# A change to a kernel

A Trainium2 kernel in Tile. Each change is traced through the code before it is run; then its result is given, and at the end why.

## The inputs

From the reference program:

~~~python
D_MODEL = 2048
BATCH = 1
SEQ = 256
DEPTH = 1
D_FF = 5632
EPS = 1e-6
SSM_WIDTH = 1024
SSM_GROUP = 16
SSM_GROUPS = SSM_WIDTH // SSM_GROUP
SSM_STATE = 64
DT_MIN = 1e-3
DT_MAX = 1e-1
N_HEADS = 16
N_KV = 4
HEADS_PER_KV = N_HEADS // N_KV
HEAD_DIM = 64
CMP_LEN = 32
CMP_STRIDE = 16
CMP_HID = 256
SEL_BLOCK = 64
N_SEL = 16
WINDOW = 512
Q_BLOCK = 128
SEL_FORCE = 1e4
NEG_INF = -1e30
N_BUCKETS = 32
MAX_DIST = 1024
Q_COLS = N_HEADS * HEAD_DIM
KV_COLS = N_KV * HEAD_DIM
NSA_GATE_COLS = 3 * N_HEADS
IN_COLS = SSM_WIDTH + Q_COLS + 6 * KV_COLS + NSA_GATE_COLS + 2 * D_MODEL
kernel_name = "hybrid_s5_nsa_macaron_block"
~~~

The reference program's inputs, by name, type and shape:

~~~text
x: float32 [1, 256, 2048]
ffn1_pre_g: float32 [1, 2048]
ffn1_w_gate: float32 [1, 2048, 5632]
ffn1_w_up: float32 [1, 2048, 5632]
ffn1_w_down: float32 [1, 5632, 2048]
ffn1_post_g: float32 [1, 2048]
mix_pre_g: float32 [1, 2048]
w_in: float32 [1, 2048, 7728]
ssm_a_re: float32 [1, 64, 64]
ssm_a_im: float32 [1, 64, 64]
ssm_log_dt: float32 [1, 64]
ssm_b_re: float32 [1, 64, 64, 16]
ssm_b_im: float32 [1, 64, 64, 16]
ssm_c_re: float32 [1, 64, 16, 64]
ssm_c_im: float32 [1, 64, 16, 64]
ssm_d: float32 [1, 1024]
ssm_glu_w1: float32 [1, 1024, 2048]
ssm_glu_w2: float32 [1, 1024, 2048]
cmp_pos: float32 [1, 32, 64]
cmp_k_w1: float32 [1, 2048, 256]
cmp_k_w2: float32 [1, 256, 64]
cmp_v_w1: float32 [1, 2048, 256]
cmp_v_w2: float32 [1, 256, 64]
nsa_w_o: float32 [1, 1024, 2048]
w_out: float32 [1, 2048, 2048]
mix_post_g: float32 [1, 2048]
ffn2_pre_g: float32 [1, 2048]
ffn2_w_gate: float32 [1, 2048, 5632]
ffn2_w_up: float32 [1, 2048, 5632]
ffn2_w_down: float32 [1, 5632, 2048]
ffn2_post_g: float32 [1, 2048]
rel_bias: float32 [32, 16]
~~~

## The kernel

This version passes the check below. Parts that the changes do not touch are left out, as marked.

~~~python
import math
import numpy as np
import concourse.bass as bass
import concourse.tile as tile
from concourse import bacc, mybir
from concourse.bass_utils import run_bass_kernel_spmd
F32 = mybir.dt.float32
F32R = mybir.dt.float32r
I32 = mybir.dt.int32
AF = mybir.ActivationFunctionType
ALU = mybir.AluOpType
AX = mybir.AxisListType
PSUM = bass.MemoryType.PSUM
DRAM = bass.MemoryType.DRAM
D = 2048
DFF = 5632
NT = 2
KD = D // 128
NBD = D // 512
KF = DFF // 128
NBF = DFF // 512
NQ = 8
EPS = 1e-6
NEG = -1e30
# ... lines 25 to 30 stand in the diff
LN2_LO = -2.12194440e-4
PI2_A = 6.28125
PI2_B = 0.0019350051879882812
PI2_C = 2 * math.pi - PI2_A - PI2_B
GELU_C = math.sqrt(2.0 / math.pi)
BUCKET_STARTS = list(range(16)) + [16, 21, 27, 35, 46, 59, 77, 99, 128, 166, 216, 256]
# ... lines 37 to 81 stand in the diff
    es = ExitStack()
    cp = es.enter_context(tc.tile_pool(name="const", bufs=1))
    st = es.enter_context(tc.tile_pool(name="stage", bufs=4))
    ap_ = es.enter_context(tc.tile_pool(name="act", bufs=1))
    wk = es.enter_context(tc.tile_pool(name="work", bufs=WORK_BUFS))
    dp = es.enter_context(tc.tile_pool(name="scratch", bufs=1, space=DRAM))
    ps = es.enter_context(tc.tile_pool(name="acc", bufs=4, space=PSUM))
    tp = es.enter_context(tc.tile_pool(name="tp", bufs=2, space=PSUM))
    xp = es.enter_context(tc.tile_pool(name="xp", bufs=2, space=PSUM))
    def work(dt=F32):
        return wk.tile([128, 512], dt, name="wk", tag="wk")
    ident = cp.tile([128, 128], F32, name="ident")
    G.memset(ident, 1.0)
    G.affine_select(out=ident, in_=ident, compare_op=ALU.is_equal, fill=0.0, base=0,
# ... lines 96 to 140 stand in the diff
            T.transpose(p[:, k, :], src[:, k * cols:(k + 1) * cols], ident)
        return p
    act_h = act_l = None
    def new_act():
        nonlocal act_h, act_l
        act_h = [ap_.tile([128, KD, 128], F32R, name=f"ah{t}", tag=f"ah{t}") for t in range(NT)]
        act_l = [ap_.tile([128, KD, 128], F32R, name=f"al{t}", tag=f"al{t}") for t in range(NT)]
    def act(t, kk):
        return act_h[t][:, kk, :], act_l[t][:, kk, :]
    def to_act(nat, t, c, gain):
        p = transpose4(nat)
        if gain is None:
            s = slice(4 * c, 4 * c + 4)
            S.activation(act_h[t][:, s, :], p, AF.Copy, scale=0.25)
            V.scalar_tensor_tensor(act_l[t][:, s, :], p, 0.25, act_h[t][:, s, :].bitcast(F32),
                                   op0=ALU.mult, op1=ALU.subtract)
            return
        for k in range(4):
            kk = 4 * c + k
            g = gains[:, gain, kk:kk + 1]
            S.activation(act_h[t][:, kk, :], p[:, k, :], AF.Copy, scale=g)
            V.scalar_tensor_tensor(act_l[t][:, kk, :], p[:, k, :], g, act_h[t][:, kk, :].bitcast(F32),
                                   op0=ALU.mult, op1=ALU.subtract)
    def square_sum(src, dst):
        j = work()
        S.activation(j, src, AF.Square, accum_out=dst)
    def rms_factor(sums, half, nm):
        f = 4.0 if half else 1.0
        s1 = cp.tile([128, 1], F32, name=nm + "s", tag=nm + "s")
        r = cp.tile([128, 1], F32, name=nm, tag=nm)
        V.tensor_reduce(s1, sums, axis=AX.X, op=ALU.add)
        V.tensor_scalar(s1, s1, f / D, f * EPS, op0=ALU.mult, op1=ALU.add)
        G.tensor_tensor(r, s1, mhalf, op=ALU.pow)
        return r
    def stats(nm):
        return [cp.tile([128, 4], F32, name=f"{nm}{t}", tag=f"{nm}{t}") for t in range(NT)]
    class Post:
        def __init__(self, gain_ap, half, resid, dst, nxt, nm):
# ... lines 179 to 245 stand in the diff
    coi2 = cp.tile([128, 2, 32], F32, name="coi2")
    a4r2 = cp.tile([128, 2, 32], F32, name="a4r2")
    a4i2 = cp.tile([128, 2, 32], F32, name="a4i2")
    def s5_params():
        w = work().rearrange("p (a b) -> p a b", b=32)
        w2 = work().rearrange("p (a b) -> p a b", b=32)
# ... lines 252 to 255 left out
        lr, li, ld = w[:, 0, :], w[:, 1, :], w[:, 2, :]
        dt, e1, mag = w[:, 3, :], w[:, 4, :], w[:, 5, :]
        t0, t1, t2, t3 = (w[:, 6 + i, :] for i in range(4))
# ... lines 259 to 288 left out
        S.activation(t2, t3, AF.Sin, scale=0.5)
        tt(t2, t2, t2, op=ALU.mult)
        ts(t2, t2, -2.0, None, op0=ALU.mult)
        tt(nre, mag, t2, op=ALU.mult)
        tt(nre, nre, e1, op=ALU.add)
        tt(nim, mag, t1, op=ALU.mult)
        ts(ar, nre, 1.0, None, op0=ALU.add)
# ... lines 296 to 298 left out
        tt(t1, li, li, op=ALU.mult)
        tt(t0, t0, t1, op=ALU.add)
        V.reciprocal(t0, t0)
        tt(t1, nre, lr, op=ALU.mult)
        tt(t2, nim, li, op=ALU.mult)
        tt(t1, t1, t2, op=ALU.add)
        tt(cor, t1, t0, op=ALU.mult)
        tt(t1, nim, lr, op=ALU.mult)
        tt(t2, nre, li, op=ALU.mult)
        tt(t1, t1, t2, op=ALU.subtract)
# ... lines 309 to 312 left out
        for step in range(2):
            orr = yr if step == 0 else a4r2[:, 0, :]
            oi = yi if step == 0 else a4i2[:, 1, :]
            tt(t0, xr, xr, op=ALU.mult)
            tt(t1, xi, xi, op=ALU.mult)
            tt(t2, xr, xi, op=ALU.mult)
            tt(orr, t0, t1, op=ALU.subtract)
            ts(oi, t2, 2.0, None, op0=ALU.mult)
# ... lines 321 to 326 stand in the diff
        w = work()
        w2 = work()
        nc.scalar.dma_start(w[:16, :32], a["rel_bias"])
        r = w2[:16, :384]
        G.memset(r[:, 256:384], -NEG)
        G.tensor_scalar(r[:, 240:256], w[:16, 16:32], -1.0, None, op0=ALU.mult)
        for b in range(16, 27):
            lo, hi = BUCKET_STARTS[b], BUCKET_STARTS[b + 1]
            G.tensor_scalar(r[:, 256 - hi:256 - lo], w[:16, 31 - b:32 - b].to_broadcast([16, hi - lo]),
                            -1.0, None, op0=ALU.mult)
        nc.scalar.dma_start(rb_one, r)
        nc.scalar.dma_start(rb_dram, rb_one.rearrange("(o h) m -> o (h m)", o=1).to_broadcast([128, 16 * 384]))
# ... lines 339 to 345 stand in the diff
        qT = mp.tile([128, NQ, 256], F32, name="qT")
        kT = mp.tile([128, 2, 2, 256], F32, name="kT")
        vN = mp.tile([128, NT, 512], F32, name="vN")
        kvc = mp.tile([128, 2, 4, 128], F32, name="kvc")
        gates = [mp.tile([128, 48], F32, name=f"gates{t}") for t in range(NT)]
        def tick(kk):
# ... lines 352 to 457 stand in the diff
            for i in range(4):
                for q in range(4):
                    S.activation(ys[32 * q:32 * q + 32, i, :], yp[32 * i:32 * i + 32, 0, 64 * q:64 * q + 64], AF.Copy)
            V.tensor_tensor(yf, yf, yp[:, 1, :], op=ALU.add)
            gelu2(yf, y2)
            oh = yth[:, ct].rearrange("p (n i) -> p i n", i=4)
            ol = ytl[:, ct].rearrange("p (n i) -> p i n", i=4)
            S.activation(oh, ys, AF.Copy, scale=0.5)
            V.scalar_tensor_tensor(ol, ys, 0.5, oh.bitcast(F32), op0=ALU.mult, op1=ALU.subtract)
        def gelu2(y, t):
            S.activation(t, y, AF.Square)
            V.tensor_scalar(t, t, GELU_C * 0.044715, GELU_C, op0=ALU.mult, op1=ALU.add)
            V.tensor_tensor(t, t, y, op=ALU.mult)
            S.activation(t, t, AF.Tanh)
# ... lines 472 to 479 stand in the diff
        for t in range(NT):
            p = transpose4(natural(acc, t))
# ... lines 482 to 488 stand in the diff
            for hf in range(2):
                for par in range(2):
                    for w in range(2):
                        S.activation(kvc[64 * par:64 * par + 64, w, hf::2, 64 * t:64 * t + 64],
                                     p[64 * hf:64 * hf + 64, w, :, :, par], AF.Copy)
        for b in range(2):
            acc = block(act, KD, tick=tick)
            for t in range(NT):
# ... lines 497 to 511 stand in the diff
        otl = npl.tile([128, NQ, 256], F32R, name="otl")
        tb = npl.tile([128, 16, 256], F32, name="tb")
        nc.scalar.dma_start(tb, bass.AP(tensor=rb_dram.tensor, offset=rb_dram.offset + 127,
                                        ap=[[16 * 384 - 1, 128], [384, 16], [1, 256]]))
        t31 = npl.tile([128, 1], F32, name="t31")
        G.memset(t31, 1.0)
        G.affine_select(out=t31, in_=t31, compare_op=ALU.is_ge, fill=0.0, base=-31,
                        pattern=[[0, 1]], channel_multiplier=1)
        pos = npl.tile([128, 16], F32, name="pos")
        nc.scalar.dma_start(pos, a["cmp_pos"])
        w2c = npl.tile([128, 2, 2, 64], F32, name="w2c")
        nc.scalar.dma_start(w2c, a["cmp_w2"])
        hid = npl.tile([128, 2, 2, 4, 32], F32, name="hid")
        G.memset(hid, 0.0)
# ... lines 526 to 547 stand in the diff
            for m in range(2):
                V.tensor_scalar(hid[:, w, m, :, 0:15], y[:, m], 0.5, None, op0=ALU.mult)
            if w == 0:
                kp = xp.tile([128, 2, 16], F32, name="xp", tag="xp")
                for hf in range(2):
# ... lines 553 to 556 left out
            else:
                vp = xp.tile([128, 64], F32, name="xp", tag="xp")
                for m in range(2):
                    T.matmul(vp, hid[:, 1, m].rearrange("p g i -> p (g i)"), w2c[:, 1, m, :],
                             start=m == 0, stop=m == 1)
                V.tensor_copy(vcN, vp)
# ... lines 563 to 569 stand in the diff
            for hf in range(2):
                hs = slice(64 * hf, 64 * hf + 64)
                sp = xp.tile([128, 8, 16], F32, name="xp", tag="xp")
                for j in range(4):
                    for aa in range(2):
                        T.matmul(sp[:, 2 * j + aa, :], qT[hs, 4 * aa + j, t * 128:(t + 1) * 128],
                                 kcT[hs, aa, :], start=True, stop=True)
# ... lines 577 to 583 stand in the diff
            V.tensor_reduce(sm_, pc, axis=AX.X, op=ALU.add)
            V.reciprocal(sm_, sm_)
            V.tensor_tensor(sm_, sm_, gates[t][:, 0:16], op=ALU.mult)
            if t == 0:
                V.tensor_scalar(sm_, sm_, t31, None, op0=ALU.mult)
            V.tensor_tensor(pc, pc, sm_.unsqueeze(2).to_broadcast([128, 16, ni]), op=ALU.mult)
            p = transpose4(pw)
            S.activation(pcT[t], p, AF.Copy)
        pieces = {}
        def probs(pr, t, hf):
            aa, j = pr // 4, pr % 4
            hd = 4 * j + 2 * aa + hf
            nk = 128 * (t + 1)
# ... lines 597 to 603 stand in the diff
            for b in range(2):
                V.tensor_tensor_reduce(out=P[:, b, :nk], in0=sp[:, b, :nk], in1=tb[:, hd, off:off + nk],
                                       op0=ALU.add, op1=ALU.min, scale=1.0, scalar=3e38,
                                       accum_out=sx[:, b:b + 1])
                S.activation(P[:, b, :nk], P[:, b, :nk], AF.Exp, scale=-1.0, bias=sx[:, b:b + 1],
                             accum_out=sx[:, 2 + b:3 + b])
            V.reciprocal(sx[:, 2:4], sx[:, 2:4])
# ... lines 611 to 630 stand in the diff
                        T.matmul(op[hs], vN[:, kb, 256 * b + 64 * g:256 * b + 64 * g + 64], pt[:, b, kb, :],
                                 start=b == 0 and kb == 0, stop=False, tile_position=(0, 64 * hf))
                T.matmul(op[hs], vcN[32 * g:32 * g + 32, :], pcT[t][32 * g:32 * g + 32, j, :],
                         start=False, stop=True, tile_position=(32 * g, 64 * hf))
            cs = slice(t * 128, (t + 1) * 128)
            S.activation(oth[:, pr, cs], op, AF.Copy)
# ... lines 637 to 641 left out
        for pr in range(NQ):
# ... lines 643 to 646 left out
        for nb in range(NBD):
            for ab in range(2):
                acc = block(act, KD, tick=tick)
                for t in range(NT):
                    w = work()
                    S.activation(w, acc[t], AF.Tanh, scale=rh[t])
                    nc.sync.dma_start(sig_dram[ab * 256 + t * 128:ab * 256 + (t + 1) * 128,
                                               nb * 512:(nb + 1) * 512], w)
        pump(len(background))
        new_act()
        def ylhs(t, kk):
            return yth[:, kk, t * 128:(t + 1) * 128], ytl[:, kk, t * 128:(t + 1) * 128]
        def olhs(t, kk):
            return oth[:, kk, t * 128:(t + 1) * 128], otl[:, kk, t * 128:(t + 1) * 128]
        pend = []
        def tick2(kk):
            if kk == 4 and pend:
                pend.pop()()
        for nb in range(NBD):
            sg = {}
# ... lines 667 to 681 left out
            zo = block(olhs, 8)
            for t in range(NT):
                V.scalar_tensor_tensor(sg[1, t], sg[1, t], 1.0, zo[t], op0=ALU.add, op1=ALU.mult)
                V.scalar_tensor_tensor(w2[t], sg[1, t], 2.0, w2[t], op0=ALU.mult, op1=ALU.add)
            def fin(nb=nb, w2=w2):
                for t in range(NT):
# ... lines 688 to 721 stand in the diff
    w = w.reshape(k // (128 * group), group, 128, n // 512, 512)
    return np.ascontiguousarray(w.transpose(3, 0, 2, 1, 4)).reshape(-1, 128, group * 512)
def _merge(parts, nb):
    parts = [p.reshape(nb, -1, 128, 1024) for p in parts]
    return np.ascontiguousarray(np.concatenate(parts, axis=1)).reshape(-1, 128, 1024)
# ... lines 727 to 732 left out
def layout(i):
# ... lines 734 to 745 left out
    ssm, q, kc, vc, ks, vs, kw, vw, gn, ga, gb = (w[:, cut[j]:cut[j + 1]] for j in range(11))
# ... lines 747 to 751 left out
    d["w_in"] = _tiles(np.concatenate([ssm, ks, kw, vs, vw, kc, vc, q] + gg, axis=1))
# ... lines 753 to 756 left out
    d["w_mix"] = _merge([_tiles(f["ssm_glu_w2"]), _tiles(f["ssm_glu_w1"]), _tiles(wo)], NBD)
    d["w_out"] = _tiles(f["w_out"])
    st = lambda v: v.reshape(32, 2, 64).transpose(1, 2, 0).reshape(128, 32)
# ... lines 760 to 784 left out
~~~

## The check

Each version is built for the chip and then run in the instruction-level simulator with its race detector on. The run must end, and the outputs must be finite and agree with the reference within bounds. A version can fail by a data race, a semaphore race, a deadlock, NaN or inf, wrong values, a read of memory that it has not written, or a refusal by the build. The simulator fills memory that was never written with NaN and refuses most reads of bytes that still belong to an earlier tile. Tile gives a tile its slot at its first write; tiles of one tag take their slots in the order in which the code first writes them, while other ready work may be reordered; a deadlock over slots is found when the kernel is built.

## Change 1, to the kernel above

~~~diff
--- before.py
+++ after.py
@@ -25,6 +25,7 @@
 RAW_BUFS = 4
 SPLIT_BUFS = 4
 AHEAD = 2
+SCAN_ENGINE = lambda nc: nc.gpsimd
 WORK_BUFS = 12
 MAGIC = 12582912.0
 LN2_HI = 0.693359375
@@ -37,45 +38,49 @@
 class Stream:
     def __init__(self, tc, pool, items):
         self.nc = tc.nc
-        self.tc = tc
         self.pool = pool
         self.items = items
         self.raw = {}
         self.parts = {}
+        self.alloc = {}
         self.pos = 0
-        for i in range(min(RAW_BUFS, len(items))):
-            self._load(i)
-    def _load(self, i):
-        if i >= len(self.items) or i in self.raw:
-            return
-        ap, k, c = self.items[i]
-        t = self.pool.tile([128, 1024], F32, name="raw", tag="raw", bufs=RAW_BUFS)
-        self.nc.sync.dma_start(t[:, : k * c], ap)
-        self.raw[i] = t[:, : k * c].rearrange("p (k c) -> p k c", k=k)
-    def _split(self, i):
-        if i >= len(self.items) or i in self.parts:
-            return
+        self.loaded = 0
+        self.split = 0
+    def load(self, n):
+        while self.loaded < min(self.split + RAW_BUFS, n, len(self.items)):
+            ap, k, c, _ = self.items[self.loaded]
+            t = self.pool.tile([128, 1024], F32, name="raw", tag="raw", bufs=RAW_BUFS)
+            self.nc.sync.dma_start(t[:, : k * c], ap)
+            self.raw[self.loaded] = t[:, : k * c].rearrange("p (k c) -> p k c", k=k)
+            self.loaded += 1
+    def _split(self):
         nc = self.nc
-        ap, k, c = self.items[i]
-        r = self.raw[i]
-        h = self.pool.tile([128, 1024], F32R, name="hi", tag="hi", bufs=SPLIT_BUFS)
-        l = self.pool.tile([128, 1024], F32R, name="lo", tag="lo", bufs=SPLIT_BUFS)
-        h = h[:, : k * c].rearrange("p (k c) -> p k c", k=k)
-        l = l[:, : k * c].rearrange("p (k c) -> p k c", k=k)
+        i = self.split
+        ap, k, c, group = self.items[i]
+        if group is None:
+            hl = [self.pool.tile([128, 1024], F32R, name=n, tag=n, bufs=SPLIT_BUFS) for n in ("hi", "lo")]
+        elif group in self.alloc:
+            t = self.alloc[group]()
+            hl = [t[:, :1024], t[:, 1024:]]
+        else:
+            return False
+        r = self.raw.pop(i)
+        h, l = (x[:, : k * c].rearrange("p (k c) -> p k c", k=k) for x in hl)
         nc.scalar.activation(h, r, AF.Copy)
         nc.vector.tensor_tensor(l, r, h.bitcast(F32), op=ALU.subtract)
         self.parts[i] = (h, l)
-        self.raw[i] = None
+        self.split += 1
+        return True
     def next(self):
         i = self.pos
         self.pos += 1
-        for j in range(i, i + AHEAD + 1):
-            self._load(j)
-            self._split(j)
-        for j in range(i, i + AHEAD + RAW_BUFS + 1):
-            self._load(j)
+        while self.split < min(i + AHEAD + 1, len(self.items)):
+            self.load(i + RAW_BUFS + AHEAD + 1)
+            if not self._split():
+                break
+        self.load(i + RAW_BUFS + AHEAD + 1)
         return self.parts.pop(i)
-def body(tc, a, tap=None):
+def body(tc, a):
     from contextlib import ExitStack
     nc = tc.nc
     V, S, G, T = nc.vector, nc.scalar, nc.gpsimd, nc.tensor
@@ -96,45 +101,72 @@
                     pattern=[[-1, 128]], channel_multiplier=1)
     mhalf = cp.tile([128, 1], F32, name="mhalf")
     V.memset(mhalf, -0.5)
+    items = []
+    def queue(ap, first=None, last=None, n=None, k=2, c=512):
+        n = ap.shape[0] if n is None else n
+        for i in range(n):
+            group = first if i < 8 else last if i >= n - 8 else None
+            items.append((ap[i], k, c, group))
+    queue(a["ffn1_gu"], first="f1")
+    queue(a["ffn1_d"], last="l1")
+    queue(a["w_in"][0:56], first="f2")
+    items.append((a["w_gate"], KD, 48, None))
+    queue(a["w_in"][56:])
+    queue(a["w_mix"])
+    queue(a["w_out"], last="l2")
+    queue(a["ffn2_gu"], first="f3")
+    queue(a["ffn2_d"], last="l3")
+    stream = Stream(tc, st, items)
     xs = [[None] * 4 for _ in range(NT)]
-    for c in range(4):
-        for t in range(NT):
+    def load_x(t):
+        for c in range(4):
             xs[t][c] = work()
             nc.sync.dma_start(xs[t][c], a["x"][t * 128:(t + 1) * 128, c * 512:(c + 1) * 512])
+    load_x(0)
     gains = cp.tile([128, 3, KD], F32, name="gains")
     nc.scalar.dma_start(gains, a["gains"])
-    items = []
-    for nm in ("ffn1_gu", "ffn1_d"):
-        items += [(a[nm][i], 2, 512) for i in range(a[nm].shape[0])]
-    n_in = a["w_in"].shape[0]
-    items += [(a["w_in"][i], 2, 512) for i in range(56)]
-    items.append((a["w_gate"], KD, 48))
-    items += [(a["w_in"][i], 2, 512) for i in range(56, n_in)]
-    for nm in ("w_mix", "w_out", "ffn2_gu", "ffn2_d"):
-        items += [(a[nm][i], 2, 512) for i in range(a[nm].shape[0])]
-    stream = Stream(tc, st, items)
+    stream.load(2)
+    load_x(1)
+    stream.load(RAW_BUFS)
     background = []
     def pump(n=1):
         for _ in range(n):
             if background:
                 background.pop(0)()
-    def block(lhs, nk, width=512, tick=None):
+    def block(lhs, nk, width=512, tick=None, held=0, between=None):
         acc = [ps.tile([128, 512], F32, name="acc", tag="acc") for _ in range(NT)]
+        def products(parts, kk, t):
+            wh, wl = parts
+            for k in range(wh.shape[1]):
+                lh, ll = lhs(t, kk + k)
+                o = acc[t][:, :width]
+                T.matmul(o, lh, wh[:, k, :], start=kk + k == 0, stop=False)
+                T.matmul(o, lh, wl[:, k, :], start=False, stop=False)
+                T.matmul(o, ll, wh[:, k, :], start=False, stop=kk + k == nk - 1)
         kk = 0
+        kept = []
         while kk < nk:
-            wh, wl = stream.next()
-            n = wh.shape[1]
-            for k in range(n):
+            parts = stream.next()
+            if kk < nk - held:
                 for t in range(NT):
-                    lh, ll = lhs(t, kk)
-                    o = acc[t][:, :width]
-                    T.matmul(o, lh, wh[:, k, :], start=kk == 0, stop=False)
-                    T.matmul(o, lh, wl[:, k, :], start=False, stop=False)
-                    T.matmul(o, ll, wh[:, k, :], start=False, stop=kk == nk - 1)
-                kk += 1
+                    products(parts, kk, t)
+            else:
+                products(parts, kk, 0)
+                kept.append((parts, kk))
+            kk += parts[0].shape[1]
             if tick is not None:
                 tick(kk)
+        if held:
+            if between is not None:
+                between(acc)
+            for parts, k0 in kept:
+                products(parts, k0, 1)
         return acc
+    def keep(name):
+        pool = tc.tile_pool(name=name, bufs=1, reuse_waits="tile")
+        pl = pool.__enter__()
+        stream.alloc[name] = lambda: pl.tile([128, 2048], F32R, name="kept", tag="kept", bufs=8)
+        return pool
     def transpose4(src, cols=128, n=4):
         p = tp.tile([128, n, 128], F32, name="tp", tag="tp")
         for k in range(n):
@@ -179,67 +211,111 @@
             self.g, self.half, self.resid, self.dst, self.nxt, self.nm = gain_ap, half, resid, dst, nxt, nm
             self.ss = stats("po" + nm)
             self.tmp = [[None] * 4 for _ in range(NT)]
-            self.r = None
-        def take(self, acc, nb):
-            gb = work()
-            nc.sync.dma_start(gb, self.g[0:1, nb * 512:(nb + 1) * 512].partition_broadcast(128))
+            self.r = [None] * NT
+            self.rn = [None] * NT
+            self.ssn = None
+        def gain(self, nb):
+            self.gb = work()
+            nc.sync.dma_start(self.gb, self.g[0:1, nb * 512:(nb + 1) * 512].partition_broadcast(128))
+        def take(self, acc, nb, t):
+            square_sum(acc[t], self.ss[t][:, nb:nb + 1])
+            self.tmp[t][nb] = work()
+            V.tensor_tensor(self.tmp[t][nb], acc[t], self.gb, op=ALU.mult)
+        def steps(self, t):
+            if self.nxt is not None and self.ssn is None:
+                new_act()
+                self.ssn = stats("pr" + self.nm)
+            self.r[t] = rms_factor(self.ss[t], self.half, f"rp{self.nm}{t}")
+            for c in range(4):
+                res = work()
+                rs = slice(t * 128, (t + 1) * 128)
+                cs = slice(c * 512, (c + 1) * 512)
+                nc.sync.dma_start(res, self.resid[rs, cs])
+                h = self.tmp[t][c]
+                V.scalar_tensor_tensor(h, h, self.r[t], res, op0=ALU.mult, op1=ALU.add)
+                nc.sync.dma_start(self.dst[rs, cs], h)
+                if self.nxt is not None:
+                    to_act(h, t, c, self.nxt)
+                    square_sum(h, self.ssn[t][:, c:c + 1])
+                yield
+            if self.nxt is not None:
+                self.rn[t] = rms_factor(self.ssn[t], False, f"rn{self.nm}{t}")
+    def run(gen):
+        for _ in gen:
+            pass
+    def project(lhs, nk, post, tick=None):
+        for nb in range(NBD):
+            post.gain(nb)
+            if nb < NBD - 1:
+                acc = block(lhs, nk, tick=tick)
+                post.take(acc, nb, 0)
+                post.take(acc, nb, 1)
+            else:
+                def between(acc):
+                    post.take(acc, nb, 0)
+                    run(post.steps(0))
+                acc = block(lhs, nk, tick=tick, held=16, between=between)
+                post.take(acc, nb, 1)
+        return post.steps(1)
+    def first_block(name, gen):
+        pool = keep(name)
+        def tick(kk):
+            next(gen, None)
+        acc = block(act, KD, held=KD, tick=tick, between=lambda acc: run(gen))
+        pool.__exit__(None, None, None)
+        return acc
+    def ffn(name, rr, gen, post, last, tables=False):
+        g0 = first_block(name, gen)
+        pools = []
+        def open_pool(nm):
+            pools.append(tc.tile_pool(name=nm, bufs=1, reuse_waits="tile"))
+            return pools[-1].__enter__()
+        hp = first_pool = open_pool("hTa")
+        pre = [None]
+        if tables:
+            pre[0] = tc.tile_pool(name="pre", bufs=1, reuse_waits="tile")
+            s5_tables(pre[0].__enter__())
+        hT = []
+        pend = []
+        def tick(kk):
+            if kk == 8 and pend:
+                pend.pop()()
+            pump()
+        def finish(nb, hs):
+            def f():
+                nonlocal hp
+                if nb == 8:
+                    if pre[0] is not None:
+                        pump(len(background))
+                        pre[0].__exit__(None, None, None)
+                    hp = open_pool("hTb")
+                x = hp.tile([128, NT, 2, 4, 128], F32R, name="hT", tag="hT", bufs=3 if nb >= 8 else 8)
+                hT.append(x)
+                for t in range(NT):
+                    p = transpose4(hs[t])
+                    S.activation(x[:, t, 0], p, AF.Copy)
+                    V.tensor_tensor(x[:, t, 1], p, x[:, t, 0].bitcast(F32), op=ALU.subtract)
+            return f
+        for nb in range(NBF):
+            g = g0 if nb == 0 else block(act, KD, tick=tick)
+            u = block(act, KD, tick=lambda kk: pump())
+            hs = []
             for t in range(NT):
-                square_sum(acc[t], self.ss[t][:, nb:nb + 1])
-                self.tmp[t][nb] = work()
-                V.tensor_tensor(self.tmp[t][nb], acc[t], gb, op=ALU.mult)
-        def finish(self):
-            if self.nxt is not None:
-                new_act()
-                ssn = stats("pr" + self.nm)
-            for t in range(NT):
-                r = rms_factor(self.ss[t], self.half, f"rp{self.nm}{t}")
-                for c in range(4):
-                    res = work()
-                    rs = slice(t * 128, (t + 1) * 128)
-                    cs = slice(c * 512, (c + 1) * 512)
-                    nc.sync.dma_start(res, self.resid[rs, cs])
-                    h = self.tmp[t][c]
-                    V.scalar_tensor_tensor(h, h, r, res, op0=ALU.mult, op1=ALU.add)
-                    nc.sync.dma_start(self.dst[rs, cs], h)
-                    if self.nxt is not None:
-                        to_act(h, t, c, self.nxt)
-                        square_sum(h, ssn[t][:, c:c + 1])
-            if self.nxt is not None:
-                return [rms_factor(ssn[t], False, f"rn{self.nm}{t}") for t in range(NT)]
-    def ffn(rr, post, extra=None):
-        with tc.tile_pool(name="hT", bufs=1, reuse_waits="tile") as hp:
-            hh = [hp.tile([128, KF, 128], F32R, name=f"hh{t}") for t in range(NT)]
-            hl = [hp.tile([128, KF, 128], F32R, name=f"hl{t}") for t in range(NT)]
-            pend = []
-            def tick(kk):
-                if kk == 8 and pend:
-                    pend.pop()()
-                pump()
-            def finish(nb, hs):
-                def f():
-                    s = slice(4 * nb, 4 * nb + 4)
-                    for t in range(NT):
-                        p = transpose4(hs[t])
-                        S.activation(hh[t][:, s, :], p, AF.Copy)
-                        V.tensor_tensor(hl[t][:, s, :], p, hh[t][:, s, :].bitcast(F32), op=ALU.subtract)
-                return f
-            for nb in range(NBF):
-                g = block(act, KD, tick=tick)
-                u = block(act, KD)
-                hs = []
-                for t in range(NT):
-                    sg = work()
-                    h = work()
-                    S.activation(sg, g[t], AF.Silu, scale=rr[t])
-                    V.scalar_tensor_tensor(h, u[t], rr[t], sg, op0=ALU.mult, op1=ALU.mult)
-                    hs.append(h)
-                pend.append(finish(nb, hs))
-                if extra is not None and nb == 0:
-                    extra()
-            for nb in range(NBD):
-                acc = block(lambda t, kk: (hh[t][:, kk, :], hl[t][:, kk, :]), KF, tick=tick)
-                post.take(acc, nb)
-            return post.finish()
+                sg = work()
+                h = work()
+                S.activation(sg, g[t], AF.Silu, scale=rr(t))
+                V.scalar_tensor_tensor(h, u[t], rr(t), sg, op0=ALU.mult, op1=ALU.mult)
+                hs.append(h)
+            pend.append(finish(nb, hs))
+        def lhs(t, kk):
+            x = hT[kk // 4]
+            return x[:, t, 0, kk % 4, :], x[:, t, 1, kk % 4, :]
+        stream.alloc[last] = lambda: first_pool.tile(
+            [128, NT, 2, 4, 128], F32R, name="hT", tag="hT", bufs=8).rearrange("p t h k c -> p (t h k c)")
+        gen2 = project(lhs, KF, post, tick=tick)
+        for p in reversed(pools):
+            p.__exit__(None, None, None)
+        return gen2
     ar = cp.tile([128, 32], F32, name="ar")
     ai2 = cp.tile([128, 2, 32], F32, name="ai2")
     cor = cp.tile([128, 32], F32, name="cor")
@@ -321,6 +397,77 @@
             xr, xi = yr, yi
         V.tensor_copy(a4r2[:, 1, :], a4r2[:, 0, :])
         ts(a4i2[:, 0, :], a4i2[:, 1, :], -1.0, None, op0=ALU.mult)
+    def bc(x, ct, two):
+        x = x[:, :, 4 * ct:4 * ct + 4] if two else x[:, 4 * ct:4 * ct + 4].unsqueeze(1).to_broadcast([128, 2, 4])
+        return x.unsqueeze(3).to_broadcast([128, 2, 4, 32])
+    in_dram = dp.tile([8, 128, 1024], F32, name="s5in")
+    out_dram = dp.tile([8, 128, 1536], F32, name="s5out")
+    def s5_tables(sp_):
+        dsk = sp_.tile([128, 8], F32, name="dsk")
+        nc.scalar.dma_start(dsk, a["ssm_d"])
+        hzs = [sp_.tile([128, 4, 128], F32, name=f"hz{i}") for i in range(2)]
+        for z in hzs:
+            G.memset(z, 0.0)
+        t12 = sp_.tile([128, 2, 2, 4, 32], F32, name="t12")
+        t1, t2 = t12[:, 0], t12[:, 1]
+        state = {}
+        def loads(ct):
+            for nm in ("b", "c"):
+                w = sp_.tile([128, 2, 4, 32], F32, name="ld", tag="ld" + nm, bufs=1)
+                nc.scalar.dma_start(w.rearrange("p r q c -> p (r q c)"), a["ssm_" + nm][ct])
+                state[nm] = w
+            state["bd"] = sp_.tile([128, 2, 4, 4, 32], F32, name="bd")
+            state["gb"] = sp_.tile([128, 2, 4, 5, 32], F32, name="gb")
+            b0, bd, gb = state["b"], state["bd"], state["gb"]
+            V.tensor_tensor(t1, b0, bc(cor, ct, False), op=ALU.mult)
+            V.tensor_tensor(t2, b0[:, ::-1], bc(coi2, ct, True), op=ALU.mult)
+            V.tensor_tensor(bd[:, :, :, 3, :], t1, t2, op=ALU.add)
+            V.tensor_copy(gb[:, 0, :, 0, :], state["c"][:, 0])
+            V.tensor_scalar(gb[:, 1, :, 0, :], state["c"][:, 1], -1.0, None, op0=ALU.mult)
+        def b_power(ct, j):
+            bd = state["bd"]
+            src = bd[:, :, :, j + 1, :]
+            V.tensor_tensor(t1, src, bc(ar, ct, False), op=ALU.mult)
+            V.tensor_tensor(t2, src[:, ::-1], bc(ai2, ct, True), op=ALU.mult)
+            V.tensor_tensor(bd[:, :, :, j, :], t1, t2, op=ALU.add)
+        def c_power(ct, k):
+            gb = state["gb"]
+            src = gb[:, :, :, k - 1, :]
+            V.tensor_tensor(t1, src, bc(ar, ct, False), op=ALU.mult)
+            V.tensor_tensor(t2, src[:, ::-1], bc(ai2, ct, True), op=ALU.mult)
+            V.tensor_tensor(gb[:, :, :, k, :], t1, t2, op=ALU.subtract)
+        def into(ct):
+            bt = sp_.tile([128, 2, 512], F32, name="bt")
+            for r in range(2):
+                p = transpose4(state["bd"][:, r].rearrange("p q j c -> p (q j c)"))
+                S.activation(bt[:, r], p, AF.Copy)
+            nc.scalar.dma_start(in_dram[ct], bt.rearrange("p r s -> p (r s)"))
+        def out_of(ct):
+            bd, gb = state["bd"], state["gb"]
+            hz = hzs[ct % 2]
+            hp = xp.tile([128, 4, 32], F32, name="xp", tag="xp")
+            for q in range(4):
+                for r in range(2):
+                    T.matmul(hp[32 * q:32 * q + 32], bd[:, r, q, 3, :],
+                             gb[:, r, q, 0:4, :], start=r == 0, stop=r == 1, tile_position=(0, 32 * q))
+            for q in range(4):
+                V.tensor_copy(hz[32 * q:32 * q + 32, :, 32 * q:32 * q + 32], hp[32 * q:32 * q + 32])
+            V.scalar_tensor_tensor(hz[:, 0, :], ident, dsk[:, ct:ct + 1], hz[:, 0, :],
+                                   op0=ALU.mult, op1=ALU.add)
+            od = out_dram[ct].rearrange("p (r q k) -> p r q k", r=3, q=4)
+            for r in range(2):
+                nc.scalar.dma_start(od[:, r], gb[:, r, :, 1:5, :].rearrange("p q k c -> p q (k c)"))
+            nc.scalar.dma_start(od[:, 2], hz)
+        background.append(s5_params)
+        background.append(bias_table)
+        for ct in range(8):
+            background.append(lambda ct=ct: loads(ct))
+            for j in (2, 1, 0):
+                background.append(lambda ct=ct, j=j: b_power(ct, j))
+            background.append(lambda ct=ct: into(ct))
+            for k in range(1, 5):
+                background.append(lambda ct=ct, k=k: c_power(ct, k))
+            background.append(lambda ct=ct: out_of(ct))
     rb_one = dp.tile([16, 384], F32, name="rb_one")
     rb_dram = dp.tile([128, 16 * 384], F32, name="rb")
     def bias_table():
@@ -339,7 +486,9 @@
     h1 = dp.tile([256, D], F32, name="h1")
     h2 = dp.tile([256, D], F32, name="h2")
     sig_dram = dp.tile([2 * 256, D], F32, name="sig")
-    def mixer(rr, post):
+    def mixer(name, rr, gen, post, last):
+        acc0 = first_block(name, gen)
+        es_mix = ExitStack()
         mp = es_mix.enter_context(tc.tile_pool(name="mix", bufs=1, reuse_waits="tile"))
         yth = mp.tile([128, 8, 256], F32R, name="yth")
         ytl = mp.tile([128, 8, 256], F32R, name="ytl")
@@ -352,106 +501,61 @@
             pump()
         def natural(acc, t):
             w = work()
-            S.activation(w, acc[t], AF.Copy, scale=rr[t])
+            S.activation(w, acc[t], AF.Copy, scale=rr(t))
             return w
         ssm = tc.tile_pool(name="ssm", bufs=1, reuse_waits="tile")
         sm = ssm.__enter__()
         uT = sm.tile([128, 8, 4, 64], F32, name="uT")
         urel = sm.tile([128, 8, 4, 64], F32, name="urel")
         st8 = sm.tile([128, 65, 2, 32], F32, name="st8")
-        bbk = sm.tile([128, 8, 2, 4, 32], F32, name="bbk")
-        hz = sm.tile([128, 4, 128], F32, name="hz")
-        dsk = sm.tile([128, 8], F32, name="dsk")
-        nc.scalar.dma_start(dsk, a["ssm_d"])
-        G.memset(hz, 0.0)
         G.memset(st8[:, 0, :, :], 0.0)
-        def big():
-            return sm.tile([128, 1280], F32, name="big", tag="big", bufs=3)
         for b in range(2):
-            acc = block(act, KD)
+            acc = acc0 if b == 0 else block(act, KD)
             for t in range(NT):
                 p = transpose4(natural(acc, t))
                 S.activation(uT[:, 4 * b:4 * b + 4, :, 32 * t:32 * t + 32],
                              p.rearrange("p c (n j) -> p c j n", j=4), AF.Copy)
             for j in range(4):
                 for q in range(4):
-                    G.tensor_copy(urel[32 * j:32 * j + 32, 4 * b:4 * b + 4, q, :],
-                                  uT[32 * q:32 * q + 32, 4 * b:4 * b + 4, j, :])
-        def bc(x, ct, two):
-            x = x[:, :, 4 * ct:4 * ct + 4] if two else x[:, 4 * ct:4 * ct + 4].unsqueeze(1).to_broadcast([128, 2, 4])
-            return x.unsqueeze(3).to_broadcast([128, 2, 4, 32])
+                    o = urel[32 * j:32 * j + 32, 4 * b:4 * b + 4, q, :]
+                    x = uT[32 * q:32 * q + 32, 4 * b:4 * b + 4, j, :]
+                    if b == 0:
+                        G.tensor_copy(o, x)
+                    else:
+                        S.activation(o, x, AF.Copy)
+        def table(src, n):
+            w = sm.tile([128, 1536], F32, name="tab", tag="tab", bufs=2)
+            nc.scalar.dma_start(w[:, :n], src)
+            return w
         def s5_in(ct):
-            w = work()
-            wv = w.rearrange("p (x r q c) -> p x r q c", x=2, r=2, q=4)
-            nc.scalar.dma_start(w[:, :256], a["ssm_b"][ct])
-            bd = big()[:, :1024].rearrange("p (r q j c) -> p r q j c", r=2, q=4, j=4)
-            t12 = work().rearrange("p (x r q c) -> p x r q c", x=2, r=2, q=4)
-            t1, t2 = t12[:, 0], t12[:, 1]
-            b0 = wv[:, 0]
-            bb = bbk[:, ct]
-            G.tensor_tensor(t1, b0, bc(cor, ct, False), op=ALU.mult)
-            G.tensor_tensor(t2, b0[:, ::-1], bc(coi2, ct, True), op=ALU.mult)
-            G.tensor_tensor(bb, t1, t2, op=ALU.add)
-            G.tensor_copy(bd[:, :, :, 3, :], bb)
-            for j in (2, 1, 0):
-                src = bd[:, :, :, j + 1, :]
-                G.tensor_tensor(t1, src, bc(ar, ct, False), op=ALU.mult)
-                G.tensor_tensor(t2, src[:, ::-1], bc(ai2, ct, True), op=ALU.mult)
-                G.tensor_tensor(bd[:, :, :, j, :], t1, t2, op=ALU.add)
-            bt = big()[:, :1024].rearrange("p (r q s) -> p r q s", r=2, q=4)
-            for r in range(2):
-                p = transpose4(bd[:, r].rearrange("p q j c -> p (q j c)"))
-                S.activation(bt[:, r], p, AF.Copy)
+            bt = table(in_dram[ct], 1024)[:, :1024].rearrange("p (r q s) -> p r q s", r=2, q=4)
             sp = xp.tile([128, 2, 4, 64], F32, name="xp", tag="xp")
             for r in range(2):
                 for q in range(4):
                     T.matmul(sp[:, r, q, :], bt[:, r, q, :], urel[:, ct, q, :], start=True, stop=True)
-            V.tensor_copy(st8[:, 1:65, :, 4 * ct:4 * ct + 4].rearrange("p n r q -> p r q n"), sp)
-        def scan(n0):
-            for n in range(n0, n0 + 8):
-                if n >= 64:
-                    break
+            S.activation(st8[:, 1:65, :, 4 * ct:4 * ct + 4].rearrange("p n r q -> p r q n"), sp, AF.Copy)
+        def scan(n0, n1):
+            for n in range(n0, n1):
                 w = sm.tile([128, 2, 2, 32], F32, name="sc", tag="sc", bufs=2)
                 x = st8[:, n]
                 y = st8[:, n + 1]
-                V.tensor_tensor(w[:, 0], x, a4r2, op=ALU.mult)
-                V.tensor_tensor(w[:, 1], x[:, ::-1], a4i2, op=ALU.mult)
-                V.tensor_tensor(y, y, w[:, 0], op=ALU.add)
-                V.tensor_tensor(y, y, w[:, 1], op=ALU.add)
+                E = SCAN_ENGINE(nc)
+                E.tensor_tensor(w[:, 0], x, a4r2, op=ALU.mult)
+                E.tensor_tensor(w[:, 1], x[:, ::-1], a4i2, op=ALU.mult)
+                E.tensor_tensor(y, y, w[:, 0], op=ALU.add)
+                E.tensor_tensor(y, y, w[:, 1], op=ALU.add)
         def s5_out(ct):
-            w = work()
-            cv = w[:, :256].rearrange("p (r q c) -> p r q c", r=2, q=4)
-            nc.scalar.dma_start(w[:, :256], a["ssm_c"][ct])
-            gb = big().rearrange("p (r q k c) -> p r q k c", r=2, q=4, k=5)
-            t12 = work().rearrange("p (x r q c) -> p x r q c", x=2, r=2, q=4)
-            t1, t2 = t12[:, 0], t12[:, 1]
-            G.tensor_copy(gb[:, 0, :, 0, :], cv[:, 0])
-            G.tensor_scalar(gb[:, 1, :, 0, :], cv[:, 1], -1.0, None, op0=ALU.mult)
-            for k in range(1, 5):
-                src = gb[:, :, :, k - 1, :]
-                G.tensor_tensor(t1, src, bc(ar, ct, False), op=ALU.mult)
-                G.tensor_tensor(t2, src[:, ::-1], bc(ai2, ct, True), op=ALU.mult)
-                G.tensor_tensor(gb[:, :, :, k, :], t1, t2, op=ALU.subtract)
-            hp = xp.tile([128, 4, 32], F32, name="xp", tag="xp")
-            for q in range(4):
-                for r in range(2):
-                    T.matmul(hp[32 * q:32 * q + 32], bbk[:, ct, r, q, :],
-                             gb[:, r, q, 0:4, :], start=r == 0, stop=r == 1,
-                             tile_position=(0, 32 * q))
-            for q in range(4):
-                V.tensor_copy(hz[32 * q:32 * q + 32, :, 32 * q:32 * q + 32], hp[32 * q:32 * q + 32])
-            V.scalar_tensor_tensor(hz[:, 0, :], ident, dsk[:, ct:ct + 1], hz[:, 0, :],
-                                   op0=ALU.mult, op1=ALU.add)
+            tab = table(out_dram[ct], 1536).rearrange("p (r q k) -> p r q k", r=3, q=4)
             yp = xp.tile([128, 2, 256], F32, name="xp", tag="xp")
             for q in range(4):
                 for r in range(2):
-                    T.matmul(yp[:, 0, 64 * q:64 * q + 64], gb[:, r, q, 1:5, :].rearrange("p k c -> p (k c)"),
+                    T.matmul(yp[:, 0, 64 * q:64 * q + 64], tab[:, r, q, :],
                              st8[:, 0:64, r, 4 * ct + q], start=r == 0, stop=r == 1)
             uf = uT[:, ct].rearrange("p j n -> p (j n)")
             for tau in range(4):
-                T.matmul(yp[:, 1, 64 * tau:256], hz[:, tau, :], uf[:, 0:256 - 64 * tau],
+                T.matmul(yp[:, 1, 64 * tau:256], tab[:, 2, tau, :], uf[:, 0:256 - 64 * tau],
                          start=tau == 0, stop=tau == 3)
-            yw = work()
+            yw = sm.tile([128, 512], F32, name="yw", tag="yw", bufs=2)
             ys = yw[:, :256].rearrange("p (i n) -> p i n", i=4)
             yf = yw[:, :256]
             y2 = yw[:, 256:]
@@ -472,8 +576,8 @@
             V.scalar_tensor_tensor(y, t, 1.0, y, op0=ALU.add, op1=ALU.mult)
         for ct in range(8):
             background.append(lambda ct=ct: s5_in(ct))
-        for n0 in range(0, 64, 8):
-            background.append(lambda n0=n0: scan(n0))
+        for n0 in range(0, 64, 4):
+            background.append(lambda n0=n0: scan(n0, n0 + 4))
         for ct in range(8):
             background.append(lambda ct=ct: s5_out(ct))
         acc = block(act, KD, tick=tick)
@@ -482,7 +586,7 @@
             S.activation(kT[:, :, :, t * 128:(t + 1) * 128], p.rearrange("p (w a) s -> p w a s", w=2), AF.Copy)
         acc = block(act, KD, tick=tick)
         for t in range(NT):
-            S.activation(vN[:, t, :], acc[t], AF.Copy, scale=rr[t])
+            S.activation(vN[:, t, :], acc[t], AF.Copy, scale=rr(t))
         acc = block(act, KD, tick=tick)
         for t in range(NT):
             p = transpose4(natural(acc, t)).rearrange("p (w a) (m x) -> p w a m x", w=2, x=2)
@@ -497,15 +601,12 @@
                 p = transpose4(natural(acc, t))
                 S.activation(qT[:, 4 * b:4 * b + 4, t * 128:(t + 1) * 128], p, AF.Copy, scale=-0.125)
         pump(len(background))
-        if tap:
-            tap("st8", st8)
         ssm.__exit__(None, None, None)
+        rh = [rr_half(rr(t), f"rh{t}") for t in range(NT)]
         acc = block(act, KD, width=48)
         for t in range(NT):
-            th = rr_half(rr[t], f"rh{t}")
-            S.activation(gates[t], acc[t][:, :48], AF.Tanh, scale=th)
+            S.activation(gates[t], acc[t][:, :48], AF.Tanh, scale=rh[t])
             V.tensor_scalar(gates[t], gates[t], 0.5, 0.5, op0=ALU.mult, op1=ALU.add)
-        rh = [rr_half(rr[t], f"rh{t}") for t in range(NT)]
         nsa = tc.tile_pool(name="nsa", bufs=1, reuse_waits="tile")
         npl = nsa.__enter__()
         oth = npl.tile([128, NQ, 256], F32R, name="oth")
@@ -526,22 +627,24 @@
         kcT = npl.tile([128, 2, 16], F32, name="kcT")
         vcN = npl.tile([128, 64], F32, name="vcN")
         pcT = [npl.tile([128, 4, 128], F32, name=f"pcT{t}") for t in range(NT)]
+        def four():
+            return npl.tile([128, 1024], F32, name="four", tag="four", bufs=5)
         def compress(w):
-            flat = npl.tile([128, 16, 4, 15], F32, name="flat", tag="flat", bufs=1)
+            flat = four()[:, :960].rearrange("p (k g i) -> p k g i", k=16, g=4)
             k0 = kvc[:, w]
             src = bass.AP(tensor=k0.tensor, offset=k0.offset, ap=[list(k0.ap[0]), [1, 16], [128, 4], [8, 15]])
             G.tensor_tensor(flat, src, pos.unsqueeze(2).unsqueeze(3).to_broadcast([128, 16, 4, 15]), op=ALU.add)
             hp = xp.tile([128, 2, 4, 15], F32, name="xp", tag="xp")
             ws = []
             for c in range(4):
-                wt = npl.tile([128, 4, 256], F32, name="cw", tag="cw", bufs=4)
+                wt = four().rearrange("p (k m) -> p k m", k=4)
                 nc.scalar.dma_start(wt, a["cmp_w1"][w, c])
                 ws.append(wt)
             for m in range(2):
                 for kt in range(16):
                     T.matmul(hp[:, m], ws[kt // 4][:, kt % 4, m * 128:m * 128 + 128], flat[:, kt],
                              start=kt == 0, stop=kt == 15)
-            hw = work()
+            hw = npl.tile([128, 512], F32, name="two", tag="two", bufs=1)
             y = hw[:, 0:120].rearrange("p (m g i) -> p m g i", m=2, g=4)
             V.tensor_copy(hw[:, 0:120], hp.rearrange("p m g i -> p (m g i)"))
             gelu2(hw[:, 0:120], hw[:, 128:248])
@@ -563,7 +666,8 @@
         def cmp_branch(t):
             ni = 15 if t else 7
             off = 31 if t else 159
-            xw = work()
+            xw = four()
+            pw = xw[:, 512:]
             x = xw[:, :256].rearrange("p (h i) -> p h i", h=16)[:, :, :ni]
             mn = xw[:, 256:272]
             sm_ = xw[:, 272:288]
@@ -577,7 +681,6 @@
                 V.tensor_tensor(x[:, hf::2], sp[:, :, :ni], tb[:, hf::2, off:off + 16 * ni - 15:16], op=ALU.add)
             V.tensor_reduce(mn, x, axis=AX.X, op=ALU.min)
             V.tensor_tensor(x, x, mn.unsqueeze(2).to_broadcast([128, 16, ni]), op=ALU.subtract)
-            pw = work()
             G.memset(pw, 0.0)
             pc = pw.rearrange("p (h i) -> p h i", h=16)[:, :, :ni]
             S.activation(pc, x, AF.Exp, scale=-1.0)
@@ -597,7 +700,9 @@
             off = 0 if t else 128
             hs = slice(64 * hf, 64 * hf + 64)
             sp = xp.tile([128, 2, 256], F32, name="xp", tag="xp")
-            P = work().rearrange("p (b s) -> p b s", b=2)
+            if hf == 0:
+                pieces[pr, t] = four().rearrange("p (h b s) -> p h b s", h=2, b=2)
+            P = pieces[pr, t][:, hf]
             sx = npl.tile([128, 4], F32, name="sx", tag="sx", bufs=4)
             for b in range(2):
                 T.matmul(sp[:, b, :nk], qT[hs, pr, t * 128:(t + 1) * 128], kT[hs, b, aa, :nk], start=True, stop=True)
@@ -611,20 +716,21 @@
             V.tensor_tensor(sx[:, 2:4], sx[:, 2:4], gates[t][:, 16 + hd:48:16], op=ALU.mult)
             for b in range(2):
                 G.tensor_scalar(P[:, b, :nk], P[:, b, :nk], sx[:, 2 + b:3 + b], None, op0=ALU.mult)
-            pieces[pr, t, hf] = P
         def values(pr, t):
             aa, j = pr // 4, pr % 4
             op = xp.tile([128, 128], F32, name="xp", tag="xp")
+            PP = pieces.pop((pr, t))
+            pts = four().rearrange("p (h b k s) -> p h b k s", h=2, b=2, k=2)
             for hf in range(2):
                 g = 2 * aa + hf
                 hs = slice(64 * hf, 64 * hf + 64)
-                P = pieces.pop((pr, t, hf))
+                P = PP[:, hf]
                 p = tp.tile([128, 2, 2, 128], F32, name="tp", tag="tp")
                 nb = t + 1
                 for b in range(2):
                     for kb in range(nb):
                         T.transpose(p[:, b, kb, :], P[:, b, kb * 128:(kb + 1) * 128], ident)
-                pt = work().rearrange("p (b k s) -> p b k s", b=2, k=2)
+                pt = pts[:, hf]
                 V.tensor_copy(pt[:, :, :nb], p[:, :, :nb])
                 for b in range(2):
                     for kb in range(nb):
@@ -688,34 +794,33 @@
                     to_act(w2[t], t, nb, None)
             pend.append(fin)
         pend.pop()()
-        for nb in range(NBD):
-            acc = block(act, KD)
-            post.take(acc, nb)
-        if tap:
-            for nm, x in (("yth", yth), ("ytl", ytl), ("oth", oth), ("otl", otl), ("ah0", act_h[0]), ("al0", act_l[0]), ("ah1", act_h[1]), ("al1", act_l[1])):
-                tap(nm, x)
         nsa.__exit__(None, None, None)
-        return post.finish()
+        es_mix.close()
+        pool = keep(last)
+        gen2 = project(act, KD, post)
+        pool.__exit__(None, None, None)
+        return gen2
     def rr_half(r, nm):
         h = cp.tile([128, 1], F32, name=nm, tag=nm)
         V.tensor_scalar(h, r, 0.5, None, op0=ALU.mult)
         return h
     new_act()
     ss0 = stats("ss0")
-    for c in range(4):
-        for t in range(NT):
+    r0 = [None] * NT
+    def first_x(t):
+        for c in range(4):
             to_act(xs[t][c], t, c, 0)
-    for t in range(NT):
+            yield
         for c in range(4):
             square_sum(xs[t][c], ss0[t][:, c:c + 1])
-    r0 = [rms_factor(ss0[t], False, f"r0{t}") for t in range(NT)]
-    def extra():
-        s5_params()
-        bias_table()
-    r1 = ffn(r0, Post(a["ffn1_post_g"], True, a["x"], h1, 1, "a"), extra=extra)
-    with ExitStack() as es_mix:
-        r2 = mixer(r1, Post(a["mix_post_g"], False, h1, h2, 2, "b"))
-    ffn(r2, Post(a["ffn2_post_g"], True, h2, a["out"], None, "c"))
+        r0[t] = rms_factor(ss0[t], False, f"r0{t}")
+    run(first_x(0))
+    post1 = Post(a["ffn1_post_g"], True, a["x"], h1, 1, "a")
+    post2 = Post(a["mix_post_g"], False, h1, h2, 2, "b")
+    post3 = Post(a["ffn2_post_g"], True, h2, a["out"], None, "c")
+    gen = ffn("f1", lambda t: r0[t], first_x(1), post1, "l1", tables=True)
+    gen = mixer("f2", lambda t: post1.rn[t], gen, post2, "l2")
+    run(ffn("f3", lambda t: post2.rn[t], gen, post3, "l3"))
     es.close()
 def _tiles(w, group=2):
     k, n = w.shape
~~~

### Trace

1. The diff, hunk by hunk.
 - `SCAN_ENGINE` moves the scan to gpsimd.
 - `Stream`: items gain a `group`; grouped items take their hi/lo halves from `self.alloc[group]()`. Tags raw, hi, lo and kept are touched.
 - `queue` gives first or last groups of 8 items; the x loads are split by `t`.
 - `block` gains `held` and `between`: t=1 products of the held items run after `between`. `keep` opens a pool of 8 kept tiles.
 - `Post` is split into `gain`, `take` and the generator `steps(t)`, which calls `new_act()` lazily; `project` and `first_block` are new.
 - `ffn` uses eleven `hT` tiles in two pools; the `l1`/`l3` groups reuse tag `hT`.
 - `s5_tables` moves S5 coefficients into DRAM `s5in` and `s5out`; the mixer reads them back through tag `tab`.
 - The NSA part uses tags `four` and `two` in place of `work()`.
 - The mixer tail is now `project(act, KD, post)`; the driver passes `rr` as lambdas.

2. Stream order. `_split` returns False when a group is not yet in `alloc`, and `next` then breaks. At the end of ffn1 the stream tries the `f2` items early, finds no `alloc["f2"]`, and leaves them raw. `keep("f2")` runs before the first `next()` that needs them. `load` is bounded by `self.split + RAW_BUFS`, so at most 4 raw tiles are outstanding. Every popped part has been split first.

3. First block, `held=KD`. The 16 k-tiles are 8 items of 2, so `kept` holds 8 entries, matching `bufs=8` and `first if i < 8`. t=0 reads `act_h[0]`, which for ffn1 `run(first_x(0))` filled. `tick` advances `first_x(1)`, and `between` runs its remainder before any t=1 product, so `act_h[1]` is written before its read here. For the mixer, `gen` is `steps(1)` of the preceding projection, which fills `act_h[1]` in the same manner.

4. Lazy factors. `rr(t)` is `post1.rn[t]`. `rn[0]` is set at the end of `run(post.steps(0))` and `rn[1]` when `between` exhausts `gen` in `first_block`. The first use, `S.activation(sg, g[t], AF.Silu, scale=rr(t))` or `natural`, comes after `first_block` returns. The values exist by then.

5. Down projection of ffn1, last `nb`=3. KF=44 and held=16, so kk 0..26 run both t, and kk 28..42 run t=0 and are kept: 8 items, group `l1`. These 8 tiles take the hTa slots of hT[0..7]. Could that cycle? `hT[kk // 4]` at kk=28 is hT[7], so the eighth kept tile (kk=42) waits for hT[7], whose last readers are the t=1 products of kk 28 and 30, written after t=0 of kk=42 in the code. Those t=1 products depend only on acc[1], on hT[7] and on the first two kept tiles, none of which wait on the eighth. Tile may issue ready work early, so they can go first. If the scheduler held PE to code order, this would be a deadlock; the printed facts leave that open, as a possibility rather than a certainty.

6. `between` in the same projection. It calls `post.take(acc, 3, 0)` and `run(post.steps(0))`. As post1 has `nxt=1` and `ssn is None`, `new_act()` rebinds `act_h` and `act_l`. The remaining t=1 products call ffn's `lhs`, which indexes `hT`, so the rebinding does not touch them. Only act tiles for the next phase change.

7. The mixer's projection: `gen2 = project(act, KD, post)`. The `lhs` given is the function `act`, whose body is `return act_h[t][:, kk, :], act_l[t][:, kk, :]`. It looks up the nonlocal lists at each call. Which lists does it find? For nb 0, 1 and 2 the calls find the tiles written by `fin` through `to_act(w2[t], t, nb, None)`. For nb=3, `held=16` equals KD=16, so `kk < nk - held` is kk < 0 and every item is kept: t=0 products for kk 0..14 read the right `act_h[0]`, and t=1 does nothing yet.

8. Then `between(acc)` runs. post2 is `Post(a["mix_post_g"], False, h1, h2, 2, "b")`, so `nxt=2`, `ssn` is None, and `steps(0)` calls `new_act()`. `act_h[0]`, `act_h[1]`, `act_l[0]` and `act_l[1]` are now fresh tiles of tags ah0, ah1, al0, al1. `steps(0)` runs c=0..3 and calls `to_act(h, 0, c, 2)`, which writes only `act_h[0]` and `act_l[0]`.

9. Back in `block`: `for parts, k0 in kept: products(parts, k0, 1)`. The first trip is k0=0: `lh, ll = lhs(1, 0)` returns `act_h[1][:, 0, :]` of the fresh tile. Is any writer of it earlier? `fin` wrote the older tile object. `steps(1)` writes the fresh one, but it is a generator returned by `return post.steps(1)` after `block`, and its first `next` comes in ffn2's `first_block`. So the middle trip k0=8 and the last, k0=14, also read a tile no instruction has written. The lines `T.matmul(o, lh, wh[:, k, :], ...)` therefore have an operand with no producer. The read precedes every write in trace order, so dependency tracking cannot supply one.

10. Remaining places. The S5 tables: `out_dram[ct]` has 1536 columns, three parts of 512; `gb` r=0,1 gives 4×128 each and `hz` 512, matching `tab[:, r, q, :]` with 128 columns and `tab[:, 2, tau, :]`. `pump(len(background))` empties the table closures before `pre` closes. The scan operands on gpsimd are SBUF tiles only; the Trainium skill's PSUM page bars that engine only from PSUM. The s5_in evacuation from PSUM is on ScalarE, which may read it.

11. Weighing. Step 9 is met on every schedule: the last quarter of the mixer's output projection for rows 128..255 reads fresh `act` tiles before their first write. Step 5's slot cycle would be met earlier but only under a strict order. The forecast is a refused read of unwritten memory, with deadlock the second possibility.

Verdict before the run: it reads memory that it has not written, or goes out of bounds (chance of passing: 4 in 100).

### Result

The version read memory that it had not written, or went out of bounds.

~~~text
RuntimeError: Attempt to read data for sbuf tensor ah1_11952 (id: 1832) accessed memory that's potentially conflicting with
  - ah1_10367 (line 178, 
~~~

## Trying a fix

Step 9 found it: `ah1_11952` is the unwritten t=1 tile that `act` looks up after `new_act()`, and line 178 belongs to the conflicting `ah1_10367`; the message is cut there. The projection must keep its old lists; binding them at its call leaves `new_act()` alone.

~~~diff
--- before.py
+++ after.py
@@ -798,5 +798,5 @@
         es_mix.close()
         pool = keep(last)
-        gen2 = project(act, KD, post)
+        gen2 = project(lambda t, kk, ah=act_h, al=act_l: (ah[t][:, kk, :], al[t][:, kk, :]), KD, post)
         pool.__exit__(None, None, None)
         return gen2
~~~

The default arguments keep the lists that `fin` filled, so the held t=1 products read written tiles. The fresh ah0 waits only for the t=0 products, already written before `between`; the fresh ah1 is first written by `steps(1)`, after the last t=1 product. No tile is added. The remaining risk is a second fault in the third `ffn` or wrong values that this stop hid; both appear less likely than a pass. Chance of passing: 85 in 100.

The patched version passed the check.

The pass confirms that the late lookup was the only fault this check met, and that the slot cycle of step 5 does not stop this build; the patched version was not run on a chip. The patch cures it: the t=1 products read the tiles that `fin` wrote, with no part of the change given up. `first_block` also passes `act`, but its `gen` rebinds no list there, so it needs no mending. The forecast's "third `ffn`" is the second of two `ffn` calls, the one named `f3`; the mixer stands between them.

## Why change 1 failed

The rule is that, for most reads, a read must follow a write of the tile it names; it comes from the check. Before the change, `Post.finish` called `new_act()` only after all blocks of its projection, so no product of that projection could see the fresh lists.

Chip harm is unclear: pool "act" has `bufs=1`, so the fresh tile probably lies on the old bytes, which still hold the right operand.

The trace in hindsight. Steps 7 to 9 decided it, and their cause is the real one. Step 4 is false at "`rn[1]` when `between` exhausts `gen`": the first block has 8 ticks and `gen` yields 4 times, so the fifth `next` already finishes it. Step 3's "`between` runs its remainder" fails likewise, since nothing remains; the conclusions of both stand. Step 5's slot cycle is settled for this build: the patched version keeps those lines, and it was built and passed.

To carry over. When a change defers some reads past a callback, check whether the callback rebinds a name that the deferred code looks up only when it is called.
